# A change to a kernel

A Trainium2 kernel in Tile for eight cores. Each change is traced through the code before it is run; then its result is given, and at the end why.

## The inputs

From the reference program:

~~~python
D_MODEL = 1024
BATCH = 1
SEQ = 512
DEPTH = 2
RG_WIDTH = 1024
RG_BLOCKS = 16
RG_BLOCK_DIM = RG_WIDTH // RG_BLOCKS
CONV_WIDTH = 4
RG_C = 8.0
SB_HEADS = 8
SB_HEAD_DIM = 64
SB_WIDTH = SB_HEADS * SB_HEAD_DIM
FOX_HEADS = 8
FOX_HEAD_DIM = 64
FOX_WIDTH = FOX_HEADS * FOX_HEAD_DIM
N_BRANCHES = 3
D_FF = 2816
Q_BLOCK = 128
N_SUBLAYERS = 3
EPS = 1e-6
IN_SIZES = (RG_WIDTH, RG_WIDTH, 3 * SB_WIDTH, 3 * FOX_WIDTH, FOX_HEADS, N_BRANCHES * D_MODEL)
N_IN = sum(IN_SIZES)
kernel_name = "hybrid_rglru_stickbreak_fox_macaron_adaln"
~~~

The reference program's inputs, by name, type and shape, before any split over the cores:

~~~text
x: bfloat16 [1, 512, 1024]
c: bfloat16 [1, 1024]
ffn1_norm: bfloat16 [2, 1024]
ffn1_w1: bfloat16 [2, 1024, 2816]
ffn1_w3: bfloat16 [2, 1024, 2816]
ffn1_w2: bfloat16 [2, 2816, 1024]
mix_norm: bfloat16 [2, 1024]
w_in: bfloat16 [2, 1024, 8200]
conv_w: bfloat16 [2, 4, 1024]
conv_b: bfloat16 [2, 1024]
rg_wa: bfloat16 [2, 16, 64, 64]
rg_ba: bfloat16 [2, 1024]
rg_wx: bfloat16 [2, 16, 64, 64]
rg_bx: bfloat16 [2, 1024]
rg_lam: bfloat16 [2, 1024]
fox_bf: bfloat16 [2, 8]
merge_b: bfloat16 [2, 3072]
w_rg: bfloat16 [2, 1024, 1024]
w_sb: bfloat16 [2, 512, 1024]
w_fox: bfloat16 [2, 512, 1024]
w_o: bfloat16 [2, 1024, 1024]
ffn2_norm: bfloat16 [2, 1024]
ffn2_w1: bfloat16 [2, 1024, 2816]
ffn2_w3: bfloat16 [2, 1024, 2816]
ffn2_w2: bfloat16 [2, 2816, 1024]
ada_w: bfloat16 [2, 1024, 9216]
ada_b: bfloat16 [2, 9216]
final_norm: bfloat16 [1024]
final_ada_w: bfloat16 [1024, 2048]
final_ada_b: bfloat16 [2048]
~~~

## The kernel

This version passes the check below.

~~~python
import heapq
import numpy as np
import ml_dtypes
import concourse.bass as bass
import concourse.tile as tile
from concourse import mybir
BF = mybir.dt.bfloat16
F32 = mybir.dt.float32
FR = mybir.dt.float32r
AF = mybir.ActivationFunctionType
OP = mybir.AluOpType
AX = mybir.AxisListType
ET = mybir.EngineType
CORES = ("core_a", "core_b", "hbm")
GROUPS = [list(range(8))]
P = 128
NCH = 4
EPS = 1e-6
CUTS = [(0, 128), (128, 128), (256, 96)]
PE, ACT, DVE, POOL = "pe", "act", "dve", "pool"
MM = 0.064
URGENCY = [
    [-0.46, -0.22, 0.69, 2.51],
    [-0.51, -0.15, 1.09, 1.69],
    [1.23, 0.24, 2.35, 2.53],
    [2.84, 3.19, 3.67, 4.04],
    [4.09, 4.18, 4.56, -0.03],
    [9.38, 6.22, 2.91, 0.67],
    [5.89, 5.85, 7.38, 8.13],
]
KIND = {'qkpost': -1, 'gated': -1}
def input_shard_spec():
    c = CORES
    return {
        "c": (None, c),
        "ffn1_w1": (None, None, c),
        "ffn1_w3": (None, None, c),
        "ffn1_w2": (None, c, None),
        "conv_w": (None, None, c),
        "conv_b": (None, c),
        "rg_wa": (None, c, None, None),
        "rg_ba": (None, c),
        "rg_wx": (None, c, None, None),
        "rg_bx": (None, c),
        "rg_lam": (None, c),
        "fox_bf": (None, c),
        "w_rg": (None, None, c),
        "w_sb": (None, None, c),
        "w_fox": (None, None, c),
        "w_o": (None, c, None),
        "ffn2_w1": (None, None, c),
        "ffn2_w3": (None, None, c),
        "ffn2_w2": (None, c, None),
        "ada_w": (None, c, None),
        "final_ada_w": (c, None),
    }
class Weave:
    HOP = 0.13
    FILL = 0.2
    def __init__(self, banks):
        self.free = {PE: 0.0, ACT: 0.0, DVE: 0.0, POOL: 0.0}
        self.done = {}
        self.banks = [0.0] * banks
        self.streams = []
        self.end = 0.0
        self.cur = None
    def spawn(self, gen, at=None, pri=None):
        st = {"g": gen, "r": self.end if at is None else at, "q": None, "p": self.cur["p"] if pri is None else pri}
        self.streams.append(st)
        self.advance(st)
    def mark(self, key, lat=0.0):
        self.done[key] = self.end + self.HOP + lat
    def release(self, n=1):
        for _ in range(n):
            heapq.heappush(self.banks, self.end + self.HOP)
    def hold(self, n):
        for _ in range(n):
            heapq.heappop(self.banks)
    def advance(self, st):
        prev, self.cur = self.cur, st
        try:
            self._step(st)
        finally:
            self.cur = prev
    def _step(self, st):
        while True:
            try:
                q = next(st["g"])
            except StopIteration:
                self.streams.remove(st)
                return
            if q[0] == "wait":
                st["r"] = max(st["r"], self.end) + q[1]
                continue
            st["q"] = q
            return
    def run(self):
        while self.streams:
            best = None
            for i, st in enumerate(self.streams):
                q = st["q"]
                if q[0] == "need":
                    if q[1] not in self.done:
                        continue
                    key = (max(st["r"], self.done[q[1]]), -1, (), i)
                else:
                    if q[3] > len(self.banks):
                        continue
                    at = max(st["r"], self.free[q[1]])
                    if q[3]:
                        at = max(at, heapq.nsmallest(q[3], self.banks)[-1])
                    key = (at, q[4] + KIND.get(st["g"].__name__, 0), st["p"], i)
                if best is None or key < best[0]:
                    best = (key, st)
            assert best is not None, [s["q"] for s in self.streams]
            (start, *_), st = best
            q = st["q"]
            if q[0] == "need":
                st["r"] = start
                save, self.end = self.end, start
                self.advance(st)
                self.end = save
                continue
            self.end = start + q[2]
            self.free[q[1]] = self.end
            self.hold(q[3])
            if q[1] == PE:
                self.end += self.FILL
            st["r"] = self.end + self.HOP
            self.advance(st)
def seg(eng, cost, banks=0, prio=0):
    return ("seg", eng, cost, banks, prio)
def need(key):
    return ("need", key)
def delay(us):
    return ("wait", us)
def _consts():
    i = np.arange(P)
    ident = np.eye(P)
    negs = np.where(i[None, :] >= i[:, None], -1e30, 0.0)
    neg = np.where(i[None, :] > i[:, None], -1e30, 0.0)
    ones = np.ones((P, P))
    tri = np.where(i[:, None] <= i[None, :], 1.0, 0.0)
    sel = np.zeros((P, 2))
    sel[1, 0] = -1.0
    return np.concatenate([ident, negs, neg, ones, tri, sel], 1).astype(ml_dtypes.bfloat16)
def kernel(tc, ins, outs):
    nc = tc.nc
    pid = nc.sync.partition_id()
    gid = nc.gpsimd.partition_id()
    consts = nc.inline_tensor(_consts(), name="k_consts")
    from contextlib import ExitStack
    with ExitStack() as st:
        const = st.enter_context(tc.sbuf_pool(name="const", bufs=1))
        wt = st.enter_context(tc.sbuf_pool(name="wt", bufs=1))
        act = st.enter_context(tc.sbuf_pool(name="act", bufs=1))
        ps = st.enter_context(tc.psum_pool(name="ps", bufs=1))
        def bank(name):
            return ps.tile([P, 512], F32, tag="bank", bufs=8, name=name)
        K = const.tile([P, 642], BF, name="K")
        ident = K[:, 0:128]
        negs = K[:, 128:256]
        neg = K[:, 256:384]
        ones = K[:, 384:512]
        tri = K[:, 512:640]
        sel = K[:, 640:641]
        xin = const.tile([64, 1024], BF, name="xin")
        crow = const.tile([1, P], BF, name="crow")
        nc.scalar.dma_start(out=crow[:], in_=ins["c"][:, :])
        nc.scalar.dma_start(out=K[:], in_=consts[:, :])
        VR = 32
        vt = const.tile([VR, P], BF, name="vt")
        rows = {}
        nrow = [0]
        nc.vector.memset(vt[:], 0.0)
        vg = const.tile([48, P], BF, name="vg")
        vf = const.tile([24, P], BF, name="vf")
        vb = [const.tile([72, P], BF, name=f"vb{l}") for l in range(2)]
        latel = []
        def put(key, src, n, eng):
            rows[key] = nrow[0]
            o = nrow[0]
            d = eng.dma_start(out=vt[o:o + n, :], in_=src)
            if not latel:
                tc.add_manual_dep(d.ins, HM[NCH - 1, 0].ins.name,
                                  mybir.DependencyInfo(mybir.DependencyClass.Sync, mybir.DependencyReason.DATA),
                                  reason="late")
            latel.append(d)
            nrow[0] += n
        def rows8(ap):
            return ap.rearrange("(v f) -> v f", f=P)
        fbf = const.tile([1, 2], BF, name="fbf")
        for c in range(NCH):
            nc.gpsimd.dma_start(out=xin[c * 16:(c + 1) * 16, :],
                                in_=ins["x"][0].rearrange("(c r t) f -> (c r) t f", r=8, t=16)[bass.ds(gid + 8 * c, 1)].rearrange("o t f -> (o t) f"))
        def late_vecs():
            yield need(("hm", NCH - 1, 0))
            yield seg(POOL, 4.5)
            put("rg_lam", ins["rg_lam"][:, :], 2, nc.gpsimd)
            put("conv_w", ins["conv_w"].rearrange("l k f -> (l k) f"), 8, nc.gpsimd)
            put("conv_b", ins["conv_b"][:, :], 2, nc.gpsimd)
            put("rg_ba", ins["rg_ba"][:, :], 2, nc.gpsimd)
            put("rg_bx", ins["rg_bx"][:, :], 2, nc.gpsimd)
            nc.gpsimd.dma_start(out=fbf[:], in_=ins["fox_bf"].rearrange("l o -> o l"))
            nc.gpsimd.dma_start(out=vb[1][:], in_=rows8(ins["ada_b"][1]))
            nc.gpsimd.dma_start(out=vf[0:8, :], in_=rows8(ins["final_norm"]))
            nc.gpsimd.dma_start(out=vf[8:24, :], in_=rows8(ins["final_ada_b"]))
            put("merge_b", ins["merge_b"].rearrange("l (v s f) -> (l v) (s f)", v=3, s=8)[:, bass.ds(gid * P, P)], 6, nc.gpsimd)
            wv.mark(("late",), 2.0)
        wblk = const.tile([P, 2, 2, P], BF, name="wblk")
        nc.gpsimd.memset(wblk[:], 0.0)
        W = {}
        paced = []
        wv = Weave(8)
        clock = [1.2]
        window = [3.2]
        def wload(out, in_, kb, rate=0.28):
            d = nc.sync.dma_start(out=out, in_=in_)
            dur = kb / 1000.0 / rate
            tot = dur
            for prev, pd in reversed(paced):
                tot += pd
                if tot > window[0] and len(paced) >= 5:
                    tc.add_manual_dep(d.ins, prev.ins.name,
                                      mybir.DependencyInfo(mybir.DependencyClass.Sync, mybir.DependencyReason.DATA),
                                      reason="pace")
                    break
            paced.append((d, dur))
            clock[0] += dur * max(1.0, 2.6 / window[0])
            return clock[0] + 0.8
        ada = {}
        def load_ada(rnd, src, c0, nv):
            ada[rnd] = []
            for v in range(nv):
                t = wt.tile([P, 1024], BF, tag="ada", bufs=6, name=f"ada_{rnd}_{v}")
                e = wload(t[:], src[:, c0 + v * 1024:c0 + (v + 1) * 1024], 262)
                ada[rnd].append(t)
            wv.done["ada", rnd] = e
        def load_ffn(l, n):
            w13 = wt.tile([P, 8, 704], BF, tag="w13", bufs=2, name=f"w13_{l}_{n}")
            s1 = ins[f"ffn{n}_w1"][l].rearrange("(k p) c -> p k c", p=P)
            s3 = ins[f"ffn{n}_w3"][l].rearrange("(k p) c -> p k c", p=P)
            for kh in range(0, 8, 2):
                wload(w13[:, kh:kh + 2, 0:352], s1[:, kh:kh + 2, :], 180)
                e = wload(w13[:, kh:kh + 2, 352:704], s3[:, kh:kh + 2, :], 180)
            w2 = wt.tile([P, 3, 1024], BF, tag="w2", bufs=2, name=f"w2_{l}_{n}")
            s2 = ins[f"ffn{n}_w2"][l]
            for m in range(2):
                wload(w2[:, m, :], s2[m * P:(m + 1) * P, :], 262)
            wload(w2[0:96, 2, :], s2[256:352, :], 196)
            W["f", l, n] = (w13, w2)
            wv.done["w", "f", l, n] = e
        def load_mix(l):
            wi = wt.tile([P, 8, 1026], BF, tag=f"wi{l}", name=f"wi_{l}")
            src = ins["w_in"][l].rearrange("(k p) c -> p k c", p=P)
            pieces = [
                (386, 0, 128), (514, 1024, 128),
                (0, 3584, 64), (64, 2048, 64), (128, 4096, 64), (192, 2560, 64),
                (256, 4608, 64), (320, 3072, 64), (384, 5120, 1),
                (642, 5128, 128), (770, 6152, 128), (898, 7176, 128),
            ]
            for d, s, w in pieces:
                for kh in range(0, 8, 4 if w == 128 else 8):
                    ke = kh + (4 if w == 128 else 8)
                    e = wload(wi[:, kh:ke, d:d + w], src[:, kh:ke, bass.ds(pid * w + s, w)], 2.05 * w * (ke - kh) / 8, 0.175)
            wv.done["w", "m", l] = e
            wr = wt.tile([P, 8, P], BF, name=f"wr_{l}")
            for kh in range(0, 8, 4):
                wload(wr[:, kh:kh + 4], ins["w_rg"][l].rearrange("(k p) c -> p k c", p=P)[:, kh:kh + 4], 131, 0.175)
            wb = wt.tile([P, 8, P], BF, name=f"wb_{l}")
            wload(wb[0:64], ins["w_fox"][l].rearrange("(k p) c -> p k c", p=64), 131, 0.175)
            wload(wb[64:128], ins["w_sb"][l].rearrange("(k p) c -> p k c", p=64), 131, 0.175)
            wo = wt.tile([P, 1024], BF, name=f"wo_{l}")
            wload(wo[:], ins["w_o"][l], 262)
            W["m", l] = (wi, wr, wb, wo)
        load_ada(0, ins["ada_w"][0], 0, 3)
        load_ffn(0, 1)
        load_ada(1, ins["ada_w"][0], 3072, 3)
        for a, nm in ((0, "rg_wa"), (1, "rg_wx")):
            for b in range(2):
                wload(wblk[64 * b:64 * b + 64, :, a, 64 * b:64 * b + 64],
                      ins[nm][:, b].rearrange("l d e -> d l e"), 16)
        load_mix(0)
        window[0] = 2.4
        load_ada(2, ins["ada_w"][0], 6144, 3)
        load_ffn(0, 2)
        load_ada(3, ins["ada_w"][1], 0, 3)
        load_ffn(1, 1)
        load_ada(4, ins["ada_w"][1], 3072, 3)
        load_mix(1)
        load_ada(5, ins["ada_w"][1], 6144, 3)
        load_ffn(1, 2)
        load_ada(6, ins["final_ada_w"], 0, 2)
        half = const.tile([P, 1], F32, name="half")
        nc.vector.memset(half[:], -0.5)
        lnh = const.tile([P, 1], F32, name="lnh")
        nc.vector.memset(lnh[:], float(np.log(0.5)))
        cps = bank("cps")
        wv.hold(2)
        nc.tensor.matmul(cps[:, 0:1], lhsT=crow[:], rhs=ones[0:1, 0:1], start=True, stop=True)
        cact = const.tile([P, 1], BF, name="cact")
        ct = const.tile([P, 1], F32, name="ct")
        nc.scalar.activation(ct[:], cps[:, 0:1], AF.Tanh, scale=0.5)
        nc.vector.tensor_scalar(out=ct[:], in0=ct[:], scalar1=0.5, scalar2=0.5, op0=OP.mult, op1=OP.add)
        nc.vector.tensor_tensor(out=cact[:], in0=ct[:], in1=cps[:, 0:1], op=OP.mult)
        wv.release()
        xcur = [None] * NCH
        xps = bank("xps")
        def load_x():
            yield seg(PE, 0.3)
            for b in range(8):
                nc.tensor.matmul(xps[:, b * 64:(b + 1) * 64], lhsT=xin[:, b * P:(b + 1) * P], rhs=ident[0:64, 0:64], start=True, stop=True)
            xv = xps[:].rearrange("p (b c t) -> p c b t", b=8, c=4)
            for c in range(NCH):
                yield seg(DVE, 0.2)
                xcur[c] = act.tile([P, 8, 16], F32, tag=f"x{c}", bufs=2, name=f"x{c}")
                nc.vector.tensor_copy(xcur[c][:], xv[:, c])
                wv.mark(("x", c))
            wv.release()
        V = const.tile([P, VR], F32, name="V")
        VB = const.tile([P, 3, 72], F32, name="VB")
        def fetch_vecs():
            yield seg(ACT, 1.6)
            nc.scalar.dma_start(out=vb[0][:], in_=rows8(ins["ada_b"][0]))
            for i, nm in enumerate(("ffn1_norm", "mix_norm", "ffn2_norm")):
                nc.scalar.dma_start(out=vg[i * 16:(i + 1) * 16, :], in_=rows8(ins[nm].rearrange("l f -> (l f)")))
        def load_v(i, src, o=0, n=72):
            yield seg(PE, 0.1, 1)
            vps = bank("vps")
            nc.tensor.matmul(vps[:, 0:n], lhsT=src[:], rhs=ident[0:n, 0:n], start=True, stop=True)
            yield seg(DVE, 0.15)
            nc.vector.tensor_copy(VB[:, i, o:o + n], vps[:, 0:n])
            wv.release()
            wv.mark(("vb", i))
        def vec(key, i=0, n=1):
            o = rows[key] + i
            return V[:, o:o + n]
        onesr = const.tile([16, P], FR, name="onesr")
        nc.vector.tensor_copy(onesr[:], ones[0:16, :])
        hv = const.tile([P, 10], F32, name="hv")
        lv = const.tile([P, 5, 2], F32, name="lv")
        cs = lv[:, 4, :]
        cwd = const.tile([P, 8, P], BF, name="cwd")
        bfb = const.tile([P, 2], F32, name="bfb")
        def derived():
            yield need(("late",))
            yield seg(PE, 0.1, 1)
            vps = bank("vps2")
            nc.tensor.matmul(vps[:, 0:VR], lhsT=vt[:], rhs=ident[0:VR, 0:VR], start=True, stop=True)
            wv.spawn(load_v(1, vb[1]))
            wv.spawn(load_v(2, vf, 48, 24))
            yield seg(DVE, 1.8)
            nc.vector.tensor_copy(V[:], vps[:, 0:VR])
            wv.release()
            nc.vector.tensor_scalar(out=hv[:, 0:2], in0=vec("rg_ba", 0, 2), scalar1=0.5, scalar2=None, op0=OP.mult)
            nc.vector.tensor_scalar(out=hv[:, 2:4], in0=vec("rg_bx", 0, 2), scalar1=0.5, scalar2=None, op0=OP.mult)
            nc.vector.tensor_scalar(out=hv[:, 4:10], in0=vec("merge_b", 0, 6), scalar1=0.5, scalar2=None, op0=OP.mult)
            for j in range(8):
                nc.vector.tensor_scalar(out=cwd[:, j, :], in0=ident, scalar1=vec("conv_w", j), scalar2=None, op0=OP.mult)
            yield seg(ACT, 3.0)
            lam = vec("rg_lam", 0, 2)
            nc.scalar.activation(lv[:, 0, :], lam, AF.Abs)
            nc.scalar.activation(lv[:, 1, :], lv[:, 0, :], AF.Exp, scale=-1.0)
            nc.scalar.activation(lv[:, 2, :], lv[:, 1, :], AF.Ln, bias=1.0)
            yield seg(DVE, 0.4)
            nc.vector.tensor_scalar(out=lv[:, 3, :], in0=lam, scalar1=0.0, scalar2=None, op0=OP.min)
            nc.vector.tensor_tensor(out=lv[:, 3, :], in0=lv[:, 2, :], in1=lv[:, 3, :], op=OP.subtract)
            nc.vector.tensor_scalar(out=cs, in0=lv[:, 3, :], scalar1=-4.0, scalar2=None, op0=OP.mult)
            yield seg(PE, 0.1, 1)
            bps = bank("bps")
            nc.tensor.matmul(bps[:, 0:2], lhsT=ones[0:1, :], rhs=fbf[:], start=True, stop=True)
            yield seg(DVE, 0.1)
            nc.vector.tensor_copy(bfb[:], bps[:, 0:2])
            wv.release()
            wv.mark(("derived",))
        mod = const.tile([P, 7, 24], F32, name="mod")
        gsv = const.tile([P, 7, 8], F32, name="gsv")
        gtv = const.tile([P, 6, 8], F32, name="gtv")
        LANES = 24
        def ada_round(rnd, nv):
            yield need(("ada", rnd))
            yield need(("adago", rnd))
            yield seg(PE, 0.03 * nv * 8, 1)
            aps = bank("aps")
            for v, t in enumerate(ada[rnd]):
                for b in range(8):
                    nc.tensor.matmul(aps[:, v * 8 + b:v * 8 + b + 1], lhsT=t[:, b * P:(b + 1) * P], rhs=cact[:], start=True, stop=True)
            yield seg(DVE, 0.1)
            n = nv * 8
            snd = act.tile([P, 24], F32, tag="asnd", bufs=2, name="asnd")
            rcv = act.tile([P, 8, 24], F32, tag="arcv", bufs=2, name="arcv")
            nc.vector.tensor_copy(snd[:, 0:n], aps[:, 0:n])
            if n < 24:
                nc.vector.memset(snd[:, n:24], 0.0)
            wv.release()
            with tc.collective(replica_groups=GROUPS, shared_outs=[rcv[:]], sems=LANES if rnd == 0 else 1, stream="ada") as cc:
                r = cc.sems[0]
                inc = cc.remote_dma_broadcast_einops(rcv[:], snd[:], remote_sem=r, repeat="R p f -> S p R f")
                cc.wait_inc(r, inc, acquire=[rcv[:]])
            yield delay(2.2 if rnd == 0 else 4.5)
            l, k = divmod(rnd, 3)
            vi = 2 if l == 2 else l
            yield need(("vb", vi))
            yield need(("vb", 2))
            yield seg(DVE, 0.8)
            red = act.tile([P, 24], F32, tag="ared", bufs=2, name="ared")
            nc.vector.tensor_reduce(red[:, 0:n], rcv[:, :, 0:n].rearrange("p r v -> p v r"), axis=AX.X, op=OP.add)
            o = 56 if l == 2 else k * 24
            nc.vector.tensor_tensor(out=mod[:, rnd, 0:n], in0=red[:, 0:n], in1=VB[:, vi, o:o + n], op=OP.add)
            g0 = 48 if l == 2 else k * 16 + l * 8
            nc.vector.scalar_tensor_tensor(out=gsv[:, rnd, :], in0=mod[:, rnd, 8:16], scalar=1.0,
                                           in1=VB[:, 2, g0:g0 + 8], op0=OP.add, op1=OP.mult)
            if rnd < 6:
                gs = 0.5 if k == 1 else 0.25
                nc.vector.tensor_scalar(out=gtv[:, rnd, :], in0=mod[:, rnd, 16:24], scalar1=gs, scalar2=gs,
                                        op0=OP.mult, op1=OP.add)
            wv.mark(("mod", rnd))
        def over_tok(ap):
            return ap.unsqueeze(2).broadcast_to([P, 8, 16])
        def agl():
            return 3.0 if wv.end < 18 else 5.2 if wv.end < 28 else 2.0 if wv.end < 100 else 1.6
        def gather(c, src, tag, buf):
            dst = act.tile([P, 8, P], BF, tag=buf, bufs=2 if buf.startswith("hr") else 1, name=tag)
            with tc.collective(replica_groups=GROUPS, shared_outs=[dst[:]], sems=1, stream=tag) as cc:
                (r,) = cc.sems
                inc = cc.remote_dma_broadcast_einops(dst[:], src, remote_sem=r, repeat="R p f -> S p R f")
                cc.wait_inc(r, inc, acquire=[dst[:]])
            return dst
        def norm(c, s):
            x = xcur[c]
            yield seg(ACT, 0.2)
            sq = act.tile([P, P], BF, tag=f"sq{c}", name="sq")
            nc.scalar.activation(sq[:], x[:].rearrange("p b t -> p (b t)"), AF.Square)
            yield seg(PE, 0.25, 1)
            sp = bank("ssq")
            for b in range(8):
                nc.tensor.matmul(sp[0:16, 0:1], lhsT=sq[:, b * 16:(b + 1) * 16], rhs=ones[:, 0:1], start=b == 0, stop=b == 7)
            yield seg(DVE, 0.1)
            ms = act.tile([16, 2], F32, tag=f"ms{c}", bufs=2, name="ms")
            nc.vector.tensor_scalar(out=ms[:, 0:1], in0=sp[0:16, 0:1], scalar1=1.0 / 1024, scalar2=EPS, op0=OP.mult, op1=OP.add)
            wv.release()
            wv.spawn(scaled(c, s, x))
            yield seg(POOL, 0.5)
            nc.gpsimd.tensor_tensor(out=ms[:, 1:2], in0=ms[:, 0:1], in1=half[0:16, :], op=OP.pow)
            yield seg(DVE, 0.14)
            dg = act.tile([16, 16], FR, tag=f"dg{c}", name="dg")
            nc.vector.tensor_scalar(out=dg[:], in0=ident[0:16, 0:16], scalar1=ms[:, 1:2], scalar2=None, op0=OP.mult)
            yield seg(PE, MM, 1)
            rp = bank("rb")
            nc.tensor.matmul(rp[:, 0:16], lhsT=onesr[:], rhs=dg[:], start=True, stop=True)
            yield need(("xg", c, s))
            xg = XG[c, s]
            yield seg(DVE, 0.53)
            nc.vector.tensor_tensor(out=xg[:], in0=xg[:], in1=rp[:, 0:16].unsqueeze(1).broadcast_to([P, 8, 16]), op=OP.mult)
            hm = act.tile([P, 8, 16], BF, tag=f"hm{c}", bufs=2, name="hm")
            HM[c, s] = nc.vector.tensor_tensor(out=hm[:], in0=xg[:], in1=over_tok(mod[:, s, 0:8]), op=OP.add)
            wv.mark(("hm", c, s))
            wv.release()
            return hm
        XG = {}
        HM = {}
        def scaled(c, s, x):
            yield need(("mod", s))
            yield seg(DVE, 0.2)
            xg = act.tile([P, 8, 16], F32, tag=f"xg{c}", name="xg")
            nc.vector.tensor_tensor(out=xg[:], in0=x[:], in1=over_tok(gsv[:, s, :]), op=OP.mult)
            XG[c, s] = xg
            wv.mark(("xg", c, s))
        def evacuate(eng, out, in_, key):
            yield seg(eng, 0.65)
            if eng == ACT:
                nc.scalar.copy(out, in_)
            else:
                nc.vector.tensor_copy(out, in_)
            wv.release()
            wv.mark(key)
        def gated(eng, snd, pt, s, o2, key):
            yield need(("mod", s))
            yield seg(eng, 1.0 if eng == ACT else 0.6)
            if eng == ACT:
                for j in range(4):
                    b = 4 * o2 + j
                    nc.scalar.activation(snd[:, :, b, :], pt[:, j * P:(j + 1) * P].rearrange("p (s t) -> p s t", s=8), AF.Copy, scale=gtv[:, s, b:b + 1])
            else:
                nc.vector.tensor_tensor(out=snd[:, :, 4 * o2:4 * o2 + 4, :].rearrange("p s b t -> p b s t"),
                                        in0=pt[:].rearrange("p (b s t) -> p b s t", b=4, s=8),
                                        in1=gtv[:, s, 4 * o2:4 * o2 + 4].unsqueeze(2).unsqueeze(3).broadcast_to([P, 4, 8, 16]), op=OP.mult)
            wv.release()
            wv.mark(key)
        def scatter_update(c, s, emit, cost):
            snd = act.tile([P, 8, 8, 16], BF, tag=f"ps{c}", name="psnd")
            for o2 in range(2):
                yield seg(PE, 4 * cost, 1)
                pt = bank("down")
                for j in range(4):
                    emit(o2 * 4 + j, pt[:, j * P:(j + 1) * P])
                wv.spawn(gated((ACT, DVE)[o2], snd, pt, s, o2, ("ev", c, s, o2)))
            yield need(("ev", c, s, 0))
            yield need(("ev", c, s, 1))
            yield seg(POOL, 0.03)
            rcv = act.tile([P, 8, P], BF, tag=f"pr{c}", name="prcv")
            with tc.collective(replica_groups=GROUPS, shared_outs=[rcv[:]], sems=1, stream=f"p{c}") as cc:
                (r,) = cc.sems
                inc = cc.remote_dma_broadcast_einops(rcv[:], snd[:].rearrange("p s b t -> p s (b t)"), remote_sem=r, rearrange="R p S f -> S p R f")
                cc.wait_inc(r, inc, acquire=[rcv[:]])
            yield delay(agl())
            yield seg(PE, 8 * MM, 1)
            rs = bank("rs")
            for r_ in range(8):
                nc.tensor.matmul(rs[:, 0:P], lhsT=ident, rhs=rcv[:, r_, :], start=r_ == 0, stop=r_ == 7)
            yield seg(DVE, 0.25)
            xn = act.tile([P, 8, 16], F32, tag=f"x{c}", bufs=2, name=f"x{c}")
            nc.vector.tensor_tensor(out=xn[:].rearrange("p b t -> p (b t)"), in0=rs[:, 0:P], in1=xcur[c][:].rearrange("p b t -> p (b t)"), op=OP.add)
            wv.release()
            xcur[c] = xn
        def ffn_act(c, s, m, sz, pt, g):
            yield seg(ACT, 0.2)
            sl = act.tile([P, P], F32, tag=f"sl{c}", bufs=2, name="sl")
            nc.scalar.activation(sl[:sz], pt[:sz, 0:P], AF.Tanh, scale=0.5)
            yield seg(DVE, 0.53)
            nc.vector.scalar_tensor_tensor(out=sl[:sz], in0=sl[:sz], scalar=1.0, in1=pt[:sz, 0:P], op0=OP.add, op1=OP.mult)
            nc.vector.tensor_tensor(out=g[:sz, m, :], in0=pt[:sz, P:2 * P], in1=sl[:sz], op=OP.mult)
            wv.release()
            wv.mark(("g", c, s, m))
        def ffn(c, s, h):
            l, k = divmod(s, 3)
            n = 1 if k == 0 else 2
            w13, w2 = W["f", l, n]
            yield need(("w", "f", l, n))
            g = act.tile([P, 3, P], BF, tag=f"g{c}", name="g")
            for m, (o, sz) in enumerate(CUTS):
                yield seg(PE, 16 * MM, 1)
                pt = bank("up")
                for half_, off in ((0, 0), (1, 352)):
                    for kk in range(8):
                        nc.tensor.matmul(pt[:sz, half_ * P:(half_ + 1) * P], lhsT=w13[:, kk, off + o:off + o + sz],
                                         rhs=h[:, :, kk, :], start=kk == 0, stop=kk == 7)
                wv.spawn(ffn_act(c, s, m, sz, pt, g))
            for m in range(3):
                yield need(("g", c, s, m))
            def emit(o, dst):
                for m, (_, sz) in enumerate(CUTS):
                    nc.tensor.matmul(dst, lhsT=w2[:sz, m, o * P:(o + 1) * P], rhs=g[:sz, m, :], start=m == 0, stop=m == 2)
            yield from scatter_update(c, s, emit, 3 * MM)
        MX = {}
        def mixer_state(l):
            d = {}
            d["xr"] = act.tile([P, 3 + 512], BF, tag="xr", name=f"xr{l}")
            d["kT"] = act.tile([P, 512], FR, tag="kT", name=f"kT{l}")
            d["v"] = act.tile([P, 4, P], BF, tag="v", name=f"v{l}")
            d["cum"] = act.tile([2, 512], F32, tag="cum", name=f"cum{l}")
            d["cumb"] = act.tile([2, 512], BF, tag="cumb", name=f"cumb{l}")
            d["hs"] = act.tile([P, 512], F32, tag="hs", name=f"hs{l}")
            MX[l] = d
        def rg(c, l, prg):
            d = MX[l]
            t0 = c * P
            j2 = c % 2
            xr = d["xr"]
            if c >= 2:
                yield need(("rgd", l, c - 2))
            if c > 0:
                yield need(("xr", l, c - 1))
            yield seg(ACT, 0.2)
            nc.scalar.copy(xr[:, 3 + t0:3 + t0 + P], prg[:, 0:P])
            wv.mark(("xr", l, c))
            yield seg(PE, 4 * MM, 1)
            pc = bank("pc")
            for j in range(4):
                nc.tensor.matmul(pc[:, 0:P], lhsT=cwd[:, l * 4 + j, :], rhs=xr[:, t0 + j:t0 + j + P], start=j == 0, stop=j == 3)
            yield seg(ACT, 0.2)
            xa = act.tile([P, P], BF, tag=f"xa{j2}", name="xa")
            nc.scalar.activation(xa[:], pc[:, 0:P], AF.Identity, bias=vec("conv_b", l))
            wv.release()
            yield seg(PE, 2 * MM, 1)
            pri = bank("pri")
            for a in range(2):
                nc.tensor.matmul(pri[:, a * P:(a + 1) * P], lhsT=wblk[:, l, a, :], rhs=xa[:], start=True, stop=True)
            yield seg(ACT, 0.8)
            ri = act.tile([P, 2, P], F32, tag=f"ri{j2}", name="ri")
            nc.scalar.activation(ri[:, 0, :], pri[:, 0:P], AF.Tanh, bias=hv[:, l:l + 1], scale=0.5)
            a = act.tile([P, P], F32, tag=f"a{j2}", name="a")
            nc.scalar.activation(a[:], ri[:, 0, :], AF.Exp, scale=cs[:, l:l + 1], bias=cs[:, l:l + 1])
            nc.scalar.activation(ri[:, 1, :], pri[:, P:2 * P], AF.Tanh, bias=hv[:, 2 + l:3 + l], scale=0.5)
            wv.release()
            yield seg(DVE, 0.4)
            a2 = act.tile([P, P], F32, tag=f"a2{j2}", name="a2")
            nc.vector.scalar_tensor_tensor(out=a2[:], in0=a[:], scalar=float(np.float32(1 - 2.0 ** -24)), in1=a[:], op0=OP.min, op1=OP.mult)
            iu = act.tile([P, P], F32, tag=f"iu{j2}", name="iu")
            nc.vector.scalar_tensor_tensor(out=iu[:], in0=ri[:, 1, :], scalar=1.0, in1=xa[:], op0=OP.add, op1=OP.mult)
            yield need(("fexp", l, c))
            yield seg(ACT, 3.2)
            fv = MX["fv", l, c]
            nc.scalar.activation(fv[:, 2, :], fv[:, 1, :], AF.Ln, bias=1.0)
            nc.scalar.activation(a2[:], a2[:], AF.Ln, scale=-1.0, bias=1.0)
            nc.scalar.activation(a2[:], a2[:], AF.Exp, scale=0.5, bias=lnh[:])
            wv.mark(("fln", l, c), -1.5)
            wv.mark(("zsq", l, c))
            yield seg(DVE, 0.8)
            nc.vector.tensor_tensor(out=iu[:], in0=iu[:], in1=a2[:], op=OP.mult)
            hs = d["hs"]
            nc.vector.tensor_tensor_scan(hs[:, t0:t0 + P], a[:], iu[:], 0.0 if c == 0 else hs[:, t0 - 1:t0], OP.mult, OP.add)
            yield need(("gz", l, c))
            yield seg(DVE, 0.2)
            gz = MX["gz", l, c]
            ya = act.tile([P, P], BF, tag=f"ya{c}", name="ya")
            nc.vector.scalar_tensor_tensor(out=ya[:], in0=gz[:], scalar=0.5, in1=hs[:, t0:t0 + P], op0=OP.mult, op1=OP.mult)
            MX["yar", l, c] = gather(c, ya[:], f"ya{c}", f"hr{c}")
            wv.mark(("yar", l, c), agl())
            wv.mark(("rgd", l, c))
        def gelu(c, l, prg):
            j2 = c % 2
            if c >= 2:
                yield need(("rgd", l, c - 2))
            yield seg(ACT, 0.2)
            zsq = act.tile([P, P], F32, tag=f"zsq{j2}", name="zsq")
            nc.scalar.activation(zsq[:], prg[:, P:2 * P], AF.Square)
            yield seg(DVE, 0.2)
            zw = act.tile([P, P], F32, tag=f"zw{j2}", name="zw")
            nc.vector.scalar_tensor_tensor(out=zw[:], in0=zsq[:], scalar=1.0 / 0.044715, in1=prg[:, P:2 * P], op0=OP.add, op1=OP.mult)
            yield seg(ACT, 0.2)
            nc.scalar.activation(zsq[:], zw[:], AF.Tanh, scale=float(np.sqrt(2.0 / np.pi) * 0.044715))
            yield seg(DVE, 0.2)
            gz = act.tile([P, P], BF, tag=f"gz{j2}", name="gz")
            nc.vector.scalar_tensor_tensor(out=gz[:], in0=zsq[:], scalar=1.0, in1=prg[:, P:2 * P], op0=OP.add, op1=OP.mult)
            MX["gz", l, c] = gz
            yield need(("xr", l, c))
            yield seg(DVE, 0.0)
            wv.release()
            wv.mark(("gz", l, c))
        def fgate(c, l, pv):
            d = MX[l]
            t0 = c * P
            yield seg(DVE, 0.3)
            nc.vector.tensor_copy(d["v"][:, c, :], pv[:, 0:P])
            fv = act.tile([P, 5, 2], F32, tag=f"fv{c}", bufs=2, name="fv")
            MX["fv", l, c] = fv
            nc.vector.tensor_scalar(out=fv[:, 3, :], in0=pv[:, 128:130], scalar1=bfb[:, l:l + 1], scalar2=0.0, op0=OP.add, op1=OP.min)
            yield seg(ACT, 0.3)
            nc.scalar.activation(fv[:, 0, :], pv[:, 128:130], AF.Abs, bias=bfb[:, l:l + 1])
            nc.scalar.activation(fv[:, 1, :], fv[:, 0, :], AF.Exp, scale=-1.0)
            wv.release()
            wv.mark(("fexp", l, c))
            yield need(("fln", l, c))
            yield seg(DVE, 0.47)
            nc.vector.tensor_tensor(out=fv[:, 4, :], in0=fv[:, 2, :], in1=fv[:, 3, :], op=OP.subtract)
            hl = act.tile([P, 2, 2], BF, tag=f"hl{c}", bufs=2, name="hl")
            nc.vector.tensor_copy(hl[:, 0, :], fv[:, 4, :])
            nc.vector.tensor_tensor(out=hl[:, 1, :], in0=fv[:, 4, :], in1=hl[:, 0, :], op=OP.subtract)
            yield seg(PE, 0.14, 1)
            cp = bank("cum")
            for j in range(2):
                nc.tensor.matmul(cp[0:2, 0:P], lhsT=hl[:, j, :], rhs=tri, start=j == 0, stop=j == 1)
            if c > 0:
                yield need(("cum", l, c - 1))
            yield seg(DVE, 0.91)
            cum = d["cum"]
            nc.vector.tensor_scalar(out=cum[:, t0:t0 + P], in0=cp[0:2, 0:P], scalar1=0.0 if c == 0 else cum[:, t0 - 1:t0],
                                    scalar2=None, op0=OP.add)
            wv.release()
            chi = act.tile([2, P], BF, tag=f"chi{c}", name="chi")
            nc.vector.tensor_copy(chi[:], cum[:, t0:t0 + P])
            nc.vector.scalar_tensor_tensor(out=d["cumb"][:, t0:t0 + P], in0=chi[:], scalar=sel[0:2, :], in1=cum[:, t0:t0 + P],
                                           op0=OP.mult, op1=OP.add)
            wv.mark(("cum", l, c))
        def fox(c, l):
            d = MX[l]
            j2 = c % 2
            nk = (c + 1) * P
            q, ybc = MX["q", l, c], MX["ybc", l, c]
            kT, v = d["kT"], d["v"]
            yield need(("qk", l, c))
            if c >= 2:
                yield need(("fx", l, c - 2))
            yield need(("cum", l, c))
            yield seg(PE, 0.5 + 0.1 * c, 1)
            z = bank("zf")
            nc.tensor.matmul(z[:, 0:nk], lhsT=q[0:64, :], rhs=kT[0:64, 0:nk], start=True, stop=False)
            nc.tensor.matmul(z[:, 0:nk], lhsT=ones[0:2, :], rhs=d["cumb"][:, 0:nk], start=False, stop=False)
            nc.tensor.matmul(z[:, nk - P:nk], lhsT=ident, rhs=neg, start=False, stop=True)
            yield seg(DVE, 0.1 + nk / 960)
            mx = act.tile([P, 3], F32, tag=f"mx{c}", bufs=2, name="mx")
            nc.vector.reduce_max(mx[:, 0:1], z[:, 0:nk], axis=AX.X, negate=True)
            yield seg(ACT, 0.1 + nk / 1200)
            pr = act.tile([P, 512], BF, tag=f"prob{j2}", name="prob")
            nc.scalar.activation(pr[:, 0:nk], z[:, 0:nk], AF.Exp, bias=mx[:, 0:1], accum_out=mx[:, 1:2])
            wv.release()
            yield seg(DVE, 0.36)
            nc.vector.reciprocal(mx[:, 2:3], mx[:, 1:2])
            dr = act.tile([P, P], BF, tag=f"dr{j2}", name="dr")
            nc.vector.tensor_scalar(out=dr[:], in0=ident, scalar1=mx[:, 2:3], scalar2=None, op0=OP.mult)
            yield seg(PE, MM * (c + 1), 1)
            pT = bank("pT")
            for kt in range(c + 1):
                nc.tensor.matmul(pT[:, kt * P:(kt + 1) * P], lhsT=pr[:, kt * P:(kt + 1) * P], rhs=dr[:], start=True, stop=True)
            yield seg(DVE, 0.1 + nk / 960)
            pTs = act.tile([P, 512], BF, tag=f"pTs{j2}", name="pTs")
            nc.vector.tensor_copy(pTs[:, 0:nk], pT[:, 0:nk])
            wv.release()
            yield seg(PE, MM * (c + 1), 1)
            yf = bank("yf")
            for kt in range(c + 1):
                nc.tensor.matmul(yf[0:64, 0:P], lhsT=v[:, kt, 0:64], rhs=pTs[:, kt * P:(kt + 1) * P], start=kt == 0, stop=kt == c)
            wv.mark(("fx", l, c))
            yield seg(ACT, 0.2)
            nc.scalar.copy(ybc[0:64, :], yf[0:64, 0:P])
            wv.release()
            wv.mark(("fy", l, c))
        def stick(c, l):
            d = MX[l]
            j2 = c % 2
            nk = (c + 1) * P
            q, ybc = MX["q", l, c], MX["ybc", l, c]
            kT, v = d["kT"], d["v"]
            yield need(("qk", l, c))
            if c >= 2:
                yield need(("sk", l, c - 2))
            yield seg(PE, 0.3 + 0.05 * c, 1)
            z = bank("zs")
            nc.tensor.matmul(z[:, 0:nk], lhsT=q[64:128, :], rhs=kT[64:128, 0:nk], start=True, stop=False)
            nc.tensor.matmul(z[:, nk - P:nk], lhsT=ident, rhs=negs, start=False, stop=True)
            yield seg(ACT, 0.1 + nk / 1200)
            tz = act.tile([P, 512], F32, tag=f"tz{j2}", name="tz")
            nc.scalar.activation(tz[:, 0:nk], z[:, 0:nk], AF.Tanh, scale=0.5)
            wv.release()
            yield seg(DVE, 0.45 + nk * 3.6 / 960)
            kp = act.tile([P, 512], F32, tag=f"kp{j2}", name="kp")
            nc.vector.tensor_scalar(out=kp[:, 0:nk], in0=tz[:, 0:nk], scalar1=-0.5, scalar2=0.5, op0=OP.mult, op1=OP.add)
            S = act.tile([P, 520], F32, tag=f"S{j2}", name="S")
            nc.gpsimd.memset(S[:, nk:nk + 1], 1.0)
            nc.vector.tensor_tensor_scan(S[:, 0:nk][:, ::-1], kp[:, 0:nk][:, ::-1], kp[:, 0:nk][:, ::-1], 1.0, OP.mult, OP.bypass)
            w = act.tile([P, 512], BF, tag=f"w{j2}", name="w")
            nc.vector.scalar_tensor_tensor(out=w[:, 0:nk], in0=tz[:, 0:nk], scalar=1.0, in1=S[:, 1:nk + 1], op0=OP.add, op1=OP.mult)
            yield seg(PE, MM * (c + 1), 1)
            wT = bank("wT")
            for kt in range(c + 1):
                nc.tensor.matmul(wT[:, kt * P:(kt + 1) * P], lhsT=w[:, kt * P:(kt + 1) * P], rhs=ident, start=True, stop=True)
            yield seg(ACT, 0.1 + nk / 1200)
            wTs = act.tile([P, 512], BF, tag=f"wTs{j2}", name="wTs")
            nc.scalar.copy(wTs[:, 0:nk], wT[:, 0:nk])
            wv.release()
            yield seg(PE, MM * (c + 1), 1)
            ysb = bank("ysb")
            for kt in range(c + 1):
                nc.tensor.matmul(ysb[0:64, 0:P], lhsT=v[:, kt, 64:128], rhs=wTs[:, kt * P:(kt + 1) * P], start=kt == 0, stop=kt == c)
            wv.mark(("sk", l, c))
            yield seg(DVE, 0.2)
            nc.vector.tensor_scalar(out=ybc[64:128, :], in0=ysb[0:64, 0:P], scalar1=0.5, scalar2=None, op0=OP.mult)
            wv.release()
            wv.mark(("sy", l, c))
        def qkpost(c, l, pqk):
            d = MX[l]
            q = MX["q", l, c]
            yield seg(ACT, 0.2)
            nc.scalar.activation(q[:], pqk[:, 0:P], AF.Copy, scale=0.125)
            yield seg(DVE, 0.2)
            nc.vector.tensor_copy(d["kT"][:, c * P:(c + 1) * P], pqk[:, P:2 * P])
            wv.release()
            wv.mark(("qk", l, c))
        def packed(c, l, h):
            yield seg(POOL, 1.1)
            hk = act.tile([P, 8, P], BF, tag=f"ps{c}", name="hk")
            nc.gpsimd.tensor_copy(hk[:].rearrange("p k (r t) -> p r k t", t=16), h)
            MX["hk", l, c] = hk
            wv.mark(("hk", l, c))
        def gates(c, l, h):
            wi = W["m", l][0]
            gt = MX["gt", l, c]
            for b in range(3):
                yield seg(PE, 8 * MM, 1, 1)
                pm = bank("pm")
                for kk in range(8):
                    nc.tensor.matmul(pm[:, 0:P], lhsT=wi[:, kk, 642 + 128 * b:770 + 128 * b], rhs=h[:, :, kk, :], start=kk == 0, stop=kk == 7)
                yield seg(ACT, 0.2)
                nc.scalar.activation(gt[:, b, :], pm[:, 0:P], AF.Tanh, bias=hv[:, 4 + 3 * l + b:5 + 3 * l + b], scale=0.5)
                wv.release()
            wv.mark(("gt", l, c))
        def mixer(c, s, h):
            l = s // 3
            wi, wr, wb, wo = W["m", l]
            yield need(("derived",))
            yield need(("w", "m", l))
            if c == 0:
                if l > 0:
                    yield need(("mixed", l - 1, NCH - 1))
                yield seg(DVE, 0.2)
                mixer_state(l)
                nc.vector.memset(MX[l]["xr"][:, 0:3], 0.0)
                nc.vector.tensor_copy(wi[:, :, 385:386], wi[:, :, 384:385])
                wv.mark(("state", l))
            yield need(("state", l))
            def proj(dst, col, n=P):
                for kk in range(8):
                    nc.tensor.matmul(dst, lhsT=wi[:, kk, col:col + n], rhs=h[:, :, kk, :], start=kk == 0, stop=kk == 7)
            yield seg(PE, 16 * MM, 1)
            MX["q", l, c] = act.tile([P, P], FR, tag=f"q{c}", name="q")
            MX["ybc", l, c] = act.tile([P, P], BF, tag=f"ybc{c}", name="ybc")
            MX["gt", l, c] = act.tile([P, 3, P], BF, tag=f"gt{c}", name="gt")
            pqk = bank("pqk")
            proj(pqk[:, 0:P], 0)
            proj(pqk[:, P:2 * P], 128)
            wv.spawn(qkpost(c, l, pqk))
            wv.spawn(packed(c, l, h))
            yield seg(PE, 16 * MM, 1)
            prg = bank("prg")
            proj(prg[:, 0:P], 386)
            proj(prg[:, P:2 * P], 514)
            wv.spawn(rg(c, l, prg))
            wv.spawn(gelu(c, l, prg))
            yield need(("hk", l, c))
            yield seg(PE, 8 * MM, 1)
            pv = bank("pv")
            hk = MX["hk", l, c]
            for kk in range(8):
                nc.tensor.matmul(pv[:, 0:130], lhsT=hk[:, kk, :], rhs=wi[:, kk, 256:386], start=kk == 0, stop=kk == 7)
            wv.spawn(fgate(c, l, pv))
            wv.spawn(stick(c, l))
            wv.spawn(fox(c, l))
            wv.spawn(gates(c, l, h))
            yield need(("fy", l, c))
            yield need(("sy", l, c))
            yield seg(POOL, 0.03)
            ybr = gather(c, MX["ybc", l, c][:], f"yb{c}", f"ps{c}")
            yield need(("yar", l, c))
            yield need(("gt", l, c))
            gt = MX["gt", l, c]
            yar = MX["yar", l, c]
            yield seg(PE, 8 * MM, 1)
            pa = bank("pa")
            for kk in range(8):
                nc.tensor.matmul(pa[:, 0:P], lhsT=wr[:, kk, :], rhs=yar[:, kk, :], start=kk == 0, stop=kk == 7)
            yield delay(agl() - 0.6)
            yield seg(PE, 10 * MM, 2)
            pbf = bank("pbf")
            pbs = bank("pbs")
            for kk in range(8):
                nc.tensor.matmul(pbf[:, 0:P], lhsT=wb[0:64, kk, :], rhs=ybr[0:64, kk, :], start=kk == 0, stop=kk == 7)
                nc.tensor.matmul(pbs[:, 0:P], lhsT=wb[64:128, kk, :], rhs=ybr[64:128, kk, :], start=kk == 0, stop=kk == 7)
            yield seg(DVE, 1.0)
            m3 = act.tile([P, 3, P], BF, tag=f"m3{c}", name="m3")
            for j, src in enumerate((pa, pbs, pbf)):
                nc.vector.scalar_tensor_tensor(out=m3[:, j, :], in0=gt[:, j, :], scalar=1.0, in1=src[:, 0:P], op0=OP.add, op1=OP.mult)
            nc.vector.tensor_tensor(out=m3[:, 0, :], in0=m3[:, 0, :], in1=m3[:, 1, :], op=OP.add)
            mix = act.tile([P, P], BF, tag=f"mix{c}", name="mix")
            nc.vector.tensor_tensor(out=mix[:], in0=m3[:, 0, :], in1=m3[:, 2, :], op=OP.add)
            wv.release(3)
            def emit(o, dst):
                nc.tensor.matmul(dst, lhsT=wo[:, o * P:(o + 1) * P], rhs=mix[:], start=True, stop=True)
            wv.mark(("mixed", l, c))
            yield from scatter_update(c, s, emit, MM)
        def chunk(c):
            yield need(("x", c))
            for s in range(6):
                wv.cur["p"] = (URGENCY[s][c], c)
                hm = yield from norm(c, s)
                h = gather(c, hm[:].rearrange("p b t -> p (b t)"), f"hr{c}", f"hr{c}")
                h = h[:].rearrange("p r (b t) -> p r b t", t=16)
                yield delay(agl())
                if c == 0:
                    wv.mark(("adago", s + 1))
                yield from (mixer(c, s, h) if s % 3 == 1 else ffn(c, s, h))
            wv.cur["p"] = (URGENCY[6][c], c)
            hm = yield from norm(c, 6)
            osn = act.tile([16, 2, 512], BF, tag=f"ps{c}", name="osn")
            for o2 in range(2):
                yield seg(PE, 4 * MM, 1)
                tp = bank("oT")
                for j in range(4):
                    nc.tensor.matmul(tp[0:16, j * P:(j + 1) * P], lhsT=hm[:, o2 * 4 + j, :], rhs=ident, start=True, stop=True)
                wv.spawn(evacuate((DVE, ACT)[o2], osn[:, o2, :], tp[0:16, :], ("ev", c, 6, o2)))
            yield need(("ev", c, 6, 0))
            yield need(("ev", c, 6, 1))
            yield seg(POOL, 0.0)
            orc = wt.tile([P, 8, 1026], BF, tag=f"wi{c % 2}", name="orc")[0:16, :, 0:1024]
            with tc.collective(replica_groups=GROUPS, shared_outs=[orc], sems=1, stream=f"o{c}") as cc:
                (r,) = cc.sems
                inc = cc.remote_dma_broadcast_einops(orc, osn[:].rearrange("p a f -> p (a f)"), remote_sem=r, repeat="R p f -> S p R f")
                cc.wait_inc(r, inc, acquire=[orc])
            nc.sync.dma_start(out=outs[0][0, c * P:(c + 1) * P, :].rearrange("(r t) f -> t r f", t=16), in_=orc)
        with tc.manual_schedule(engines={ET.PE, ET.Activation, ET.DVE}):
            wv.done["adago", 0] = 0.0
            wv.end = 3.6
            wv.spawn(late_vecs(), pri=(0, 0), at=13.0)
            wv.spawn(fetch_vecs(), pri=(-1, 0), at=3.0)
            wv.spawn(load_x(), pri=(-1, 0), at=5.6)
            wv.spawn(load_v(0, vb[0]), pri=(-1, 1), at=5.0)
            wv.spawn(load_v(2, vg, 0, 48), pri=(-1, 1), at=5.0)
            wv.spawn(ada_round(0, 3), pri=(-1, 2))
            for c in range(NCH):
                wv.spawn(chunk(c), pri=(0, c))
            wv.spawn(derived(), pri=(0, 8), at=14.0)
            for rnd in range(1, 7):
                wv.spawn(ada_round(rnd, 3 if rnd < 6 else 2), pri=(-1, 9))
            wv.run()
~~~

## The check

Each version is built for the chip and then run in the instruction-level simulator with its race detector on. The run must end, and the outputs must be finite and agree with the reference within bounds. A version can fail by a data race, a semaphore race, a deadlock, NaN or inf, wrong values, a read of memory that it has not written, or a refusal by the build. The simulator fills memory that was never written with NaN and refuses most reads of bytes that still belong to an earlier tile. Tile gives a tile its slot at its first write; tiles of one tag take their slots in the order in which the code first writes them, while other ready work may be reordered; a deadlock over slots is found when the kernel is built.

## Change 1, to the kernel above

~~~diff
--- before.py
+++ after.py
@@ -19,16 +19,8 @@
 CUTS = [(0, 128), (128, 128), (256, 96)]
 PE, ACT, DVE, POOL = "pe", "act", "dve", "pool"
 MM = 0.064
-URGENCY = [
-    [-0.46, -0.22, 0.69, 2.51],
-    [-0.51, -0.15, 1.09, 1.69],
-    [1.23, 0.24, 2.35, 2.53],
-    [2.84, 3.19, 3.67, 4.04],
-    [4.09, 4.18, 4.56, -0.03],
-    [9.38, 6.22, 2.91, 0.67],
-    [5.89, 5.85, 7.38, 8.13],
-]
-KIND = {'qkpost': -1, 'gated': -1}
+URGENCY = [[s + 0.3 * c for c in range(NCH)] for s in range(7)]
+KIND = {}
 def input_shard_spec():
     c = CORES
     return {
@@ -235,7 +227,7 @@
                 t = wt.tile([P, 1024], BF, tag="ada", bufs=6, name=f"ada_{rnd}_{v}")
                 e = wload(t[:], src[:, c0 + v * 1024:c0 + (v + 1) * 1024], 262)
                 ada[rnd].append(t)
-            wv.done["ada", rnd] = e
+            wv.done["ada", rnd] = e + (6.0 if rnd else 0.0)
         def load_ffn(l, n):
             w13 = wt.tile([P, 8, 704], BF, tag="w13", bufs=2, name=f"w13_{l}_{n}")
             s1 = ins[f"ffn{n}_w1"][l].rearrange("(k p) c -> p k c", p=P)
@@ -829,7 +821,7 @@
             pa = bank("pa")
             for kk in range(8):
                 nc.tensor.matmul(pa[:, 0:P], lhsT=wr[:, kk, :], rhs=yar[:, kk, :], start=kk == 0, stop=kk == 7)
-            yield delay(agl() - 0.6)
+            yield delay(agl() - 0.2)
             yield seg(PE, 10 * MM, 2)
             pbf = bank("pbf")
             pbs = bank("pbs")
~~~

### Trace

1. The hunks, in order.
 - `URGENCY` becomes `s + 0.3 * c`. It is read only as `wv.cur["p"]`, the third sort field of `Weave.run`.
 - `KIND = {}` removes the -1 that `qkpost` and `gated` had in the second sort field.
 - `wv.done["ada", rnd] = e + (6.0 if rnd else 0.0)` moves the modelled arrival of the ada rounds 1 to 6.
 - `delay(agl() - 0.2)` in `mixer` is 0.4 us longer than before.
 - No tile, shape, tag, semaphore or instruction is added or removed. What changes is the order in which the generators emit PE, ACT and DVE work under `tc.manual_schedule`, and so the first-write order of the tags.

2. Question: are all lookups still defined? `norm` and `chunk` read `URGENCY[s][c]` for s 0..5 and `URGENCY[6][c]`. The new list is 7 by 4. `KIND.get(..., 0)` works on an empty dict. `NCH` is defined above its use. The sort key holds floats and tuples `(float, int)` as before, and `i` makes it unique. Closed.

3. Dependencies named by `need` cannot be broken by priority, because `if q[1] not in self.done: continue`. The places to test are therefore reads with no `need` of their own. The first is K of earlier chunks: `fox` and `stick` read `kT[..., 0:nk]` but need only `("qk", l, c)`.
 - For c = 2 the reads cover chunks 0, 1 and 2. `qkpost(1)` must have been emitted before `stick(2)`'s first matmul.
 - `qkpost(c)` is spawned after chunk c's first proj segment. Both its segments carry the chunk's `p`.
 - With `KIND` empty, two `qkpost` streams compete by ready time, then by `p`. For s = 1 these are 1.0, 1.3, 1.6, 1.9, and for s = 4 they are 4.0 to 4.9: chunk order.
 - The old table put chunk 1 ahead of 0 at s = 1 (0.24 against 1.23) and chunk 3 first at s = 4 (-0.03). The new one is the more orderly.
 So this holds if the proj segments go in chunk order, which step 4 tests.

4. Question: can a later chunk overtake an earlier one into the mixer? `agl()` falls from 5.2 to 2.0 at 28 us, so a chunk that gathers at 27.5 wakes at 32.7, and one that gathers at 30.4 wakes at 32.4.
 - Mix weights: 1025 columns times 2.05 kB at 0.175 is about 12 us. With the earlier loads, `("w","m",0)` is near 27.6.
 - Round 1's ada arrives at about 15.3 + 6 = 21.3, and `mod(1)` comes after the 4.5 delay and a DVE segment of 0.8, near 28 at the earliest. Chunk 0's `hm` at s = 1 comes after that, and its gather wakes one `agl()` delay later.
 - Chunk 1 scatters near 23.7, has x near 29, `hm` near 30.5 and wakes near 32.5. It may wake before chunk 0.
 - Both then meet `yield need(("state", l))`, marked only by chunk 0 after its DVE segment. Chunk 0's proj has `r = end + HOP` and chunk 1's `done` is the same `end + HOP`. The tie goes to `p`: 1.0 before 1.3. Chunk 0 is first.
 - Chunks 1 and 2: at s = 0 their scatters are about one FFN of PE work apart (24 up groups and 8 down groups, near 4.6 us), more than the 3.2 us step in `agl()`. Chunk 2 and chunk 3 both fall after 28, with equal delays.
 - The second step, 2.0 to 1.6 at 100 us, only reorders chunks less than 0.4 us apart.
 No overtaking is shown, though the margin is an estimate.

5. Question: does `stick` read `v[:, kt, 64:128]` before `fgate` writes it? There is no `need` for it. `fgate`'s first DVE segment is ready just after `pv`. `stick`'s first DVE segment waits for a PE and an ACT segment, so its `r` is later. When DVE frees and both have `at = free`, `p` is equal and `fgate` was spawned first, so its `i` is smaller. The v copy is emitted before `kp`, and `ysb` comes after `kp`. For `fox`, the `("cum", l, c)` chain covers v of every chunk up to c. Closed while the chunks stay in order.

6. Layer turnover. `mixer_state(1)` follows `need(("mixed", 0, 3))`, but a reader of layer 0's `kT` in chunk 2 has no such need. Would chunk 2's fox come later than chunk 3's finished mixer? Chunk 2's `p` (1.6) beats chunk 3's 1.9 and anything chunk 0 does at s = 4 (4.0). A lagging chunk always outranks a leading one under `s + 0.3 * c`, so layer 0 drains first. The same argument covers the `j2` tags (`zsq`, `xa`, `tz`), which also carry `need(("rgd", l, c - 2))`, `("sk"...)` and `("fx"...)`.

7. PSUM banks. The PSUM page gives 8 banks, and the tag has 8. `norm` takes `rb` and then waits on `("xg", c, s)`, which needs `mod`. With +6 us these are held longer.
 - Trip with all four chunks waiting: 4 banks held. `ada_round` needs 1 for `aps`, so 4 remain. `scaled` needs none.
 - A chunk holding `rb` does not hold `pa`, because its main generator is sequential. At most four are held that way.
 - `prg` is held by `gelu` until `rgd(c - 2)`. That needs `pv`, `pc`, `pri` of chunks 0 or 1, which complete without waiting for chunks 2 or 3.
 - `cp` in `fgate` waits for `("cum", l, c - 1)`, a chain with its start at c = 0.
 `pbf` and `pbs` ask for two banks together through `nsmallest(q[3])`, so neither is held half-taken. `release` follows the last emitted reader in `gelu` (after `("xr", l, c)`) and in `fgate`, so each new bank finds one whose readers are already emitted. No exhaustion appears.

8. Slots against the sync queue. `ada` has 6 slots. Round 2's load needs round 0's matmuls, and round 3's needs round 1's.
 - `load_ffn(1, 1)` sits behind `load_ada(3)`. PE reads those weights at s = 3, after `mod(3)`, so after rounds 1, 2 and 3 have been emitted.
 - It also takes the `w13` slot of ffn(0, 1), whose readers at s = 0 carry `p` below 1.
 - `load_ada(6)` sits behind `load_ffn(1, 2)`, which needs every chunk's s = 2 FFN. Round 6 is emitted after `("adago", 6)`, when chunk 0 is in s = 5. Chunk 3 at s = 2 has `p` 2.9 and outranks it.
 The six microseconds only move rounds later. `("adago", s + 1)` is marked by chunk 0 before it needs `mod(s + 1)`, so no cycle closes there.

9. Shared activation slots. `ps{c}` serves psnd, hk, ybr and osn. Each successor is emitted after its predecessor's reads: `pv` before `("fy")` and `("sy")`, and `pbf`/`pbs` before `psnd`. `hr{c}` has two slots for h, yar and the next h. `need(("gt", l, c))` puts the last read of h before `scatter_update`. `orc` on `wi0` follows chunk 3's s = 1 readers through `need(("mixed", l - 1, NCH - 1))` and likely the other chunks' by priority, and on `wi1` it likely follows the s = 4 readers by priority.

10. `gated` without -1 is still enforced by `need(("ev", c, s, 0))` and `need(("ev", c, s, 1))` before the send. The 0.4 us delay alters only emission time: `cc.wait_inc(..., acquire=[dst[:]])` orders the real arrival of `ybr`.

11. Weighing. The change is a plainer list schedule with the same dependencies. The riskiest access is `stick`'s read of earlier chunks of `kT`, which rests on chunk order. It closes by `yield need(("state", l))` for chunk 0 and by the monotone `URGENCY` for the rest. The remaining doubt is an overtaking near an `agl()` step, or an unforeseen slot cycle. The forecast is a pass, probably slower.

Verdict before the run: it passes the check (chance of passing: 83 in 100).

### Result

The version passed the check.

## Why change 1 passed

A near version read memory that it had not written, or went out of bounds:

~~~text
concourse.bass_interp.WorkerFailure: Worker process crashed during simulation: 1 (exit code 1), 2 (exit code 1), 3 (exit code 1), 4 (exit code 1), 5 (exit code 1), 7 (exit code 1), 8 (exit code 1)
Worker 1 raised RuntimeError: Attempt to read data for sbuf tensor hs1_3357 (id: 409) accessed memory that's potentially conflicting with
- hs0_1057 (line 553, id: 143)
~~~

From that version to this one:

~~~diff
--- before.py
+++ after.py
@@ -20,14 +20,6 @@
 PE, ACT, DVE, POOL = "pe", "act", "dve", "pool"
 MM = 0.064
-URGENCY = [
-    [-0.46, -0.22, 0.69, 2.51],
-    [-0.51, -0.15, 1.09, 1.69],
-    [1.23, 0.24, 2.35, 2.53],
-    [2.84, 3.19, 3.67, 4.04],
-    [4.09, 4.18, 4.56, -0.03],
-    [9.38, 6.22, 2.91, 0.67],
-    [5.89, 5.85, 7.38, 8.13],
-]
-KIND = {'qkpost': -1, 'gated': -1}
+URGENCY = [[s + 0.3 * c for c in range(NCH)] for s in range(7)]
+KIND = {}
 def input_shard_spec():
     c = CORES
~~~

The weakest place is the cross-chunk read in `rg`: `tensor_tensor_scan(hs[:, t0:t0 + P], ..., hs[:, t0 - 1:t0], ...)`. It takes its initial value from the column chunk c-1 writes. The stream needs `("xr", l, c - 1)`, which orders only the xr copy, and `("rgd", l, c - 2)`, which covers chunk c-2. No `need` names the scan of c-1.

The order therefore rests on the emulated scheduler's key `(at, q[4] + KIND..., st["p"], i)`. Here `s + 0.3 * c` gives 4.0, 4.3, 4.6, 4.9 at s = 4, so the earlier chunk wins ties. `at` is compared first, so the table alone does not fix the order; the pass shows that no scan read its neighbour's column too early.

The near version kept the old `KIND`, which does not name `rg`, and the old table, where row 4 is `[4.09, 4.18, 4.56, -0.03]`, so chunk 3 wins ties against chunk 2. Its run read hs1 bytes that still belonged to hs0. Both share tag "hs", which has one slot, so the column had not been rewritten in layer 1. Chunk 3 before chunk 2 is the likely pair; the message names no chunk.

The lines also stand in the first kernel, with that table. There only its modelled start times can have kept chunk 3's scan behind chunk 2's in layer 1, since neither a `need` nor row 4 does. The rule, that a read must follow its writer in the emitted order, is from the code; the refusal is from the message.

On a chip. No chip run of this version is shown, and a pass in the simulator leaves that open.

The trace in hindsight. The forecast was right. Step 3 decided it by reading the priorities, but the search for reads without a `need` covered only kT there and v in step 5, and no step examined the hs scan; the pass shows that access held.

Step 2 is false about `norm`: only `chunk` reads `URGENCY`. Step 3 is false in "(0.24 against 1.23)" at s = 1: row 1 has -0.51 and -0.15, so chunk 0 was ahead. It is also false in "need only `("qk", l, c)`": `fox` needs `("cum", l, c)` too, and both need c-2. Step 4's "24 up groups" should be 6, of 8 matmuls each (48 in all). Step 6's "always outranks" is false: `at` comes before `p`.

Step 4's overtaking estimates were a guess; the result leaves no refused read from them.

To carry over. When emission priorities change in a manually scheduled kernel, list every read of an earlier chunk's columns, scan initial values included, and check that a `need` names that writer rather than a neighbouring key such as ("xr", l, c - 1).
